# Two-layer trunk with attention, state-space, pooling and feed-forward branches

A Trainium2 kernel in Tile, and a series of changes to it. Each change is traced through the code, then its result is given.

Each of the two layers normalizes and modulates `x`, splits the result into F32R high and low tiles, and projects it on TensorE with three products per weight block. The mixer runs attention as a loop over the residues `r` and a loop over near blocks, next to a chunked state-space scan and a pooling branch; `ORDER` interleaves their steps while the code is traced. VectorE and ScalarE evacuate PSUM, which is divided into two two-bank `pa` slots and four one-bank slots of `psB`. SBUF tiles rotate through tagged pools, of which `io` has 16 slots and `p4` has 3, and some layout changes go through DRAM tiles by DMA. Tracked dependencies between tiles order the engines, and a slot is reused only after the last access to its earlier tile.

## The inputs

The reference program's inputs, by name, type and shape:

~~~text
x: float32 [1, 1024, 1024]
c: float32 [1, 1024]
positions: int32 [1, 1024]
ada_w: float32 [2, 1024, 6144]
ada_b: float32 [2, 6144]
norm1_g: float32 [2, 1024]
w_in: float32 [2, 1024, 2568]
ssd_conv_w: float32 [2, 4, 1024]
ssd_conv_b: float32 [2, 1024]
ssd_dt_bias: float32 [2, 8]
ssd_a_log: float32 [2, 8]
ssd_d: float32 [2, 8]
ssd_norm_g: float32 [2, 512]
pool_w: float32 [2, 4, 64, 64]
pool_scale: float32 [2, 256]
w_out: float32 [2, 1024, 1024]
norm2_g: float32 [2, 1024]
ffn_up: float32 [2, 1024, 5632]
ffn_conv_w: float32 [2, 3, 5632]
ffn_conv_b: float32 [2, 5632]
ffn_down: float32 [2, 2816, 1024]
final_g: float32 [1024]
~~~

## The kernel

This version passes the check below. Parts that the changes do not touch are left out, as marked.

~~~python
import math
from contextlib import ExitStack
import concourse.bass as bass
import concourse.tile as tile
from concourse import mybir
from concourse._compat import with_exitstack
F32 = mybir.dt.float32
F32R = mybir.dt.float32r
BF16 = mybir.dt.bfloat16
I32 = mybir.dt.int32
AF = mybir.ActivationFunctionType
ALU = mybir.AluOpType
AX = mybir.AxisListType
PSUM = bass.MemoryType.PSUM
T = 1024
D = 1024
L = 2
EPS = 1e-6
NFF = 22
FG = 2
NDN = 9
ADA = 2
ORDER = ("B0 a2 C0 a3 X0 a3 X1 a5 b2 z0 b2 s2 B1 b2 s4 z1 b4 s3 b3 C1 X2 X3 u0 t1 m2 u1 t1 p0 z2 t2 p1 z3 t2 o x q1 t1 q1 t1 "
         "y n1 v0 n1 v1 q6")
WP4 = 8 * 132
CUTS = ((0, 512, 1024), (0, 512, 1024), (0, 512, 1024))
_COLS = [("n1g", 8), ("n2g", 8), ("adab", 48), ("cw", 32), ("cb", 8), ("sng", 4), ("psc", 2),
         ("fw", 132), ("fb", 44), ("dsk", 4), ("dtb", 8), ("alog", 8)]
_OFF = {}
_n = 0
for _k, _w in _COLS:
    _OFF[_k] = _n
    _n += _w
NPAR = _n
CH_B = (4, 8)
CH_C = (5, 9)
CH_XS = (6, 7, 10, 11)
CH_Z = (12, 13, 14, 15)
CH_U = (16, 17)
@with_exitstack
def tile_trunk(ctx, tc, xT_d, c_d, ck_d, adas_d, pos_d, par_d, fg_d, adaw_d, win_d, wv_d, poolw_d, wout_d, up_d, down_d, down4_d,
# ... lines 42 to 46 left out
    const = ctx.enter_context(tc.tile_pool(name="const", bufs=1))
    hp = ctx.enter_context(tc.tile_pool(name="hp", bufs=16))
    iop = ctx.enter_context(tc.tile_pool(name="iop", bufs=16))
    p4p = ctx.enter_context(tc.tile_pool(name="p4p", bufs=3))
    p2p = ctx.enter_context(tc.tile_pool(name="p2p", bufs=3))
    rawp = ctx.enter_context(tc.tile_pool(name="rawp", bufs=2))
    whp = ctx.enter_context(tc.tile_pool(name="whp", bufs=4))
    wlp = ctx.enter_context(tc.tile_pool(name="wlp", bufs=4))
    smp = ctx.enter_context(tc.tile_pool(name="smp", bufs=2))
    psA = ctx.enter_context(tc.tile_pool(name="psA", bufs=2, space=PSUM))
    psB = ctx.enter_context(tc.tile_pool(name="psB", bufs=4, space=PSUM))
    drp = ctx.enter_context(tc.tile_pool(name="drp", bufs=1, space=bass.MemoryType.DRAM))
    nosync = mybir.DependencyInfo(mybir.DependencyClass.NoSync, mybir.DependencyReason.DATA)
    insync = mybir.DependencyInfo(mybir.DependencyClass.Sync, mybir.DependencyReason.DATA)
    def after(ins, dep, info=nosync):
        if dep is not None:
            tc.add_manual_dep(ins.ins, dep.ins.name, info, reason="order of the phases")
        return ins
    def ht(name):
        return hp.tile([128, T], F32R, tag="h", name=name)
    def io(name, dt=F32):
        return iop.tile([128, T], dt, tag="io", name=name)
    def p4(name, dt=F32, n=T):
        return p4p.tile([128, WP4], dt, tag="p4", name=name)[:, 0:n]
    def p2(name, tag, bufs):
        return p2p.tile([128, 512], F32, tag=tag, name=name, bufs=bufs)
    def pa(name):
        return psA.tile([128, T], F32, tag="pa", name=name)
    def pb(name, tag):
        return psB.tile([128, 512], F32, tag=tag, name=name, bufs=2 if tag == "ps" else 1)
    def sm(name, n, tag=None, bufs=None):
        return smp.tile([128, n], F32, tag=tag or name, name=name, bufs=bufs or 1)
    HALF = (slice(0, 512), slice(512, 1024))
    PARTS = [[slice(a, b) for a, b in zip(p, p[1:])] for p in CUTS]
    ident = const.tile([128, 128], F32, name="ident")
    tri = const.tile([128, 128], F32, name="tri")
    ones = const.tile([128, 128], F32, name="ones")
    neg = const.tile([128, 512], F32, name="neg")
    crow = const.tile([128, 48], F32, name="crow")
    sel = const.tile([48, 8], F32R, name="sel")
    trig = p2p.tile([128, 512], F32, tag="pt", name="trig", bufs=2)[:, 0:192].rearrange("p (i t) -> p i t", i=3)
    fg = const.tile([128, 8], F32, name="fg")
    eps = const.tile([128, 1], F32, name="eps")
    cact = const.tile([128, D], F32, name="cact")
    ccol = const.tile([128, 8], F32, name="ccol")
    par = [const.tile([128, NPAR], F32, name=f"par{l}") for l in range(L)]
    mod = [const.tile([128, 48], F32, name=f"mod{l}") for l in range(L)]
    mod2 = const.tile([128, 8], F32, name="mod2")
    acol = [const.tile([128, 16], F32, name=f"acol{l}") for l in range(L)]
# ... lines 96 to 98 left out
    posi = const.tile([128, 64], I32, name="posi")
# ... lines 100 to 103 left out
    def P(l, key, i=0, n=1):
        o = _OFF[key] + i
        return par[l][:, o:o + n]
    x = []
    for k in range(8):
        t = io(f"x{k}")
        nc.sync.dma_start(t, xT_d[k])
        x.append(t)
    ang = sm("ang", 64, tag="u1")
    kk_ = sm("angk", 64, tag="u2")
    rr = sm("angr", 64, tag="rc")
    dve.tensor_copy(ang, posi)
    dve.tensor_scalar(ang, ang, crow[:, 0:1], None, op0=ALU.mult)
    MAGIC = 1.5 * 2.0 ** 23
    dve.tensor_scalar(kk_, ang, 1.0 / (2 * math.pi), MAGIC, op0=ALU.mult, op1=ALU.add)
    dve.tensor_scalar(kk_, kk_, MAGIC, None, op0=ALU.subtract)
    C1 = 6.28125
    C2 = 0.0019350051879882812
    C3 = 2 * math.pi - C1 - C2
    dve.scalar_tensor_tensor(rr, kk_, -C1, ang, ALU.mult, ALU.add)
    dve.scalar_tensor_tensor(rr, kk_, -C2, rr, ALU.mult, ALU.add)
    dve.scalar_tensor_tensor(rr, kk_, -C3, rr, ALU.mult, ALU.add)
    PI_ = 3.1415925
    dve.tensor_scalar(rr, rr, PI_, -PI_, op0=ALU.min, op1=ALU.max)
    act.activation(trig[:, 1, :], rr, AF.Sin)
    dve.tensor_scalar(trig[:, 2, :], trig[:, 1, :], -1.0, None, op0=ALU.mult)
    dve.tensor_scalar(kk_, rr, math.pi / 2, -2 * math.pi, op0=ALU.is_gt, op1=ALU.mult)
    dve.scalar_tensor_tensor(rr, rr, math.pi / 2, kk_, ALU.add, ALU.add)
    dve.tensor_scalar(rr, rr, PI_, -PI_, op0=ALU.min, op1=ALU.max)
    act.activation(trig[:, 0, :], rr, AF.Sin)
    trig_d = drp.tile([3, 8, T], F32, name="trig_d")
    for i, t in ((0, 0), (1, 2), (2, 1)):
        nc.scalar.dma_start(trig_d[i].rearrange("f (a t) -> (f a) t", t=64), trig[:, t, :])
    act.activation(ccol, ccol, AF.Silu)
    act.activation(cact, cact, AF.Silu)
    def ada_col(l, j):
        for i in range(2):
            raw = rawp.tile([128, 528], F32, tag="raw", name="araw")
            r = raw[:, 0:512]
            nc.sync.dma_start(r, adaw_d[l, j, :, HALF[i]])
            dve.scalar_tensor_tensor(r, r, 1.0, cact[:, HALF[i]], ALU.mult, ALU.mult,
                                     accum_out=mod[l][:, j:j + 1] if i == 0 else mod2[:, j % 8:j % 8 + 1])
        if j % 8 == 7:
            s = slice(j - 7, j + 1)
            dve.tensor_tensor(mod[l][:, s], mod[l][:, s], mod2, op=ALU.add)
            ada_fin(l, j // 8, 0, 8)
    def ada_fin(l, part, k, n):
        s = slice(part * 8 + k, part * 8 + k + n)
        dve.tensor_tensor(mod[l][:, s], mod[l][:, s], P(l, "adab", part * 8 + k, n), op=ALU.add)
        if part in (1, 4):
            w = (0 if part == 1 else 8) + k
            dve.scalar_tensor_tensor(acol[l][:, w:w + n], mod[l][:, s], 1.0,
                                     P(l, "n1g" if part == 1 else "n2g", k, n), ALU.add, ALU.mult)
    def wcast(raw, n):
        hi = whp.tile([128, 528], F32R, tag="wh", name="whi")
        lo = wlp.tile([128, 528], F32R, tag="wl", name="wlo")
        act.copy(hi[:, 0:n], raw)
        dve.tensor_tensor(lo[:, 0:n], raw, hi[:, 0:n].bitcast(F32), op=ALU.subtract)
        return hi, lo
    def wload(src, n):
        return [wcast(wraw(src[:, i * n:(i + 1) * n], n), n) for i in range(2)]
    def vweights(l):
        return wload(wv_d[l, 0], 528) + wload(wv_d[l, 1], 528)
    def table(dep):
        return after(nc.scalar.preload_act_table_set("natural_log_exp_and_others"), dep)
    def rstd_from(ss_ps, n, out, tmp, tab):
        after(act.activation(out, ss_ps, AF.Ln, bias=eps, scale=1.0 / n), tab)
        act.activation(out, out, AF.Exp, scale=-0.5)
        dve.scalar_tensor_tensor(tmp, out, -0.5 / n, out, ALU.mult, ALU.mult)
        dve.scalar_tensor_tensor(tmp, ss_ps, n * EPS, tmp, ALU.add, ALU.mult)
        dve.scalar_tensor_tensor(out, tmp, 1.5, out, ALU.add, ALU.mult)
    def square_add(acc, t, first):
        if first:
            return act.activation(acc, t, AF.Square)
        sq = p2("sq", "nh", 3)[:, 0:acc.shape[-1]]
        r = act.activation(sq, t, AF.Square)
        dve.tensor_tensor(acc, acc, sq, op=ALU.add)
        return r
    def rstd(acc, n, tab):
        w = acc.shape[-1]
        ps = pb("ssps", "pt")[:, 0:w]
        mm(ps, ones, acc, start=True, stop=True)
        rs = p2("rs", "nr", 2)[:, 0:w]
        rstd_from(ps, n, rs, acc, tab)
        return rs
    def modulate(l, which, k, hs, rs, hi, lo):
        t = p2("ht", "nh", 3)[:, 0:rs.shape[-1]]
        dve.scalar_tensor_tensor(t, x[k][:, hs], acol[l][:, which * 8 + k:which * 8 + k + 1], rs, ALU.mult, ALU.mult)
        j = (24 if which else 0) + k
        shc = mod[l][:, j:j + 1]
        act.activation(hi[k][:, hs], t, AF.Identity, bias=shc)
        dve.scalar_tensor_tensor(lo[k][:, hs], t, shc, hi[k][:, hs].bitcast(F32), ALU.add, ALU.subtract)
    def htiles(name):
        t = [(ht(f"{name}h"), ht(f"{name}l")) for _ in range(8)]
        return [a for a, _ in t], [b for _, b in t]
    def gemm(ps, w, hi, lo, s, kk):
        n = len(w)
        for i in range(n):
            (wh, wl), k = w[i], kk[i]
            mm(ps, wh, hi[k][:, s], start=i == 0, stop=False)
            mm(ps, wh, lo[k][:, s], start=False, stop=False)
            mm(ps, wl, hi[k][:, s], start=False, stop=i == n - 1)
    def cols(hi, lo, n):
        return [(hi[:, k * 128:(k + 1) * 128], lo[:, k * 128:(k + 1) * 128]) for k in range(n)]
    def chunk_w(src):
        return [w for hi, lo in wload(src, 512) for w in cols(hi, lo, 4)]
    def proj_half(w, ps, hi, lo, hf):
        gemm(ps[:, HALF[hf]], w, hi, lo, HALF[hf], range(8))
    def proj(src, hi, lo, name, begun=None):
        if begun:
            w, ps = begun
        else:
            w, ps = chunk_w(src), pa(name)
            proj_half(w, ps, hi, lo, 0)
        proj_half(w, ps, hi, lo, 1)
        return ps
    def wspare(raw, p4s):
        if p4s:
            t = p4("wkeep", F32R)
            hi, lo = t[:, 0:512], t[:, 512:1024]
        else:
            hi, lo = [p2p.tile([128, 512], F32R, tag="th", name="wkeep", bufs=2)[:] for _ in range(2)]
        act.copy(hi, raw)
        dve.tensor_tensor(lo, raw, hi.bitcast(F32), op=ALU.subtract)
        return cols(hi, lo, 4)
    def wraw(src, n):
        raw = rawp.tile([128, 528], F32, tag="raw", name="wraw")
        nc.sync.dma_start(raw[:, 0:n], src)
        return raw[:, 0:n]
    hh = htiles("h1")
    acc = p4("xacc")
    for k in range(8):
        if k == 0:
            act.activation(acc, x[k], AF.Square)
        else:
            sq = p4("xsq")
            lsq = act.activation(sq, x[k], AF.Square)
            dve.tensor_tensor(acc, acc, sq, op=ALU.add)
    xtab = table(lsq)
    rs = p4("xrs")
    for hf in range(2):
        ps = pb("xps", ("pt", "po")[hf])
        mm(ps, ones, acc[:, HALF[hf]], start=True, stop=True)
        rstd_from(ps, D, rs[:, HALF[hf]], p2("xtmp", "nr", 2), xtab)
    wv0 = vweights(0)
    for hn in range(2):
# ... lines 250 to 252 left out
        for kk in range(4):
            raw = io("sraw")
            nc.sync.dma_start(raw, adas_d[hn * 4 + kk])
            for i in range(2):
# ... lines 257 to 260 left out
        for i in range(4):
            mm(col[:, i:i + 1], rsb[0:1, i * 128:(i + 1) * 128], ones[0:1, 0:1], start=True, stop=True)
        act.copy(mod[0][:, 8 + hn * 4:12 + hn * 4], col[:, 0:4])
        ada_fin(0, 1, hn * 4, 4)
        for k in range(hn * 4, hn * 4 + 4):
            raw = io("araw")
            nc.sync.dma_start(raw, adaw_d[0, k])
            dve.scalar_tensor_tensor(raw, raw, 1.0, cact, ALU.mult, ALU.mult, accum_out=mod[0][:, k:k + 1])
            ada_fin(0, 0, k, 1)
            t = p4("xt")
            act.activation(t, x[k], AF.Identity, scale=acol[0][:, k:k + 1], bias=mod[0][:, k:k + 1])
            act.copy(hh[0][k], t)
# ... lines 273 to 279 left out
    x_d = drp.tile([8, 128, T], F32, name="x_d")
    def mixer_start(l, hi, lo, wv):
        vs = [io(f"V{i}")[:].rearrange("p (b n) -> p b n", n=256) for i in range(2)]
        return {"l": l, "h": (hi, lo), "w": wv, "V": vs, "dt": sm("dtt", 64)}
    def vproj(st, blocks, tags):
        tiles = []
        for t in tags:
            if t == "pa":
                a = pa("vpa")
                tiles += [a[:, 0:264], a[:, 512:776]]
            else:
                tiles.append(pb("vps", t)[:, 0:264])
        hi, lo = st["h"]
        for k in range(8):
            wh, wl = st["w"][k // 2]
            o = (k % 2) * 264
            for ps, b in zip(tiles, blocks):
                hc = hi[k][:, b * 128:(b + 1) * 128]
                lc = lo[k][:, b * 128:(b + 1) * 128]
                mm(ps, hc, wh[:, o:o + 264], start=k == 0, stop=False)
                mm(ps, hc, wl[:, o:o + 264], start=False, stop=False)
                mm(ps, lc, wh[:, o:o + 264], start=False, stop=k == 7)
        for ps, b in zip(tiles, blocks):
            act.copy(st["V"][b // 4][:, b % 4, :], ps[:, 0:256])
            dve.tensor_tensor(st["dt"][:, b * 8:b * 8 + 8], ps[:, 256:264], P(st["l"], "dtb", 0, 8), op=ALU.add)
    def layer(l, hi, lo, end, st):
        nonlocal x
        cwh = sm("cwh", 40)
        dve.tensor_scalar(cwh, par[l][:, _OFF["cw"]:_OFF["cw"] + 40], 0.5, None, op0=ALU.mult)
        x_src = [xT_d[k] if l == 0 else x_d[k] for k in range(8)]
        cosT = io("cosT")
        sinT = io("sinT")
        for g in range(4):
            for i in range(2):
                nc.scalar.dma_start(cosT[16 * g + 8 * i:16 * g + 8 * i + 8], trig_d[0])
            nc.scalar.dma_start(sinT[16 * g:16 * g + 16], trig_d[1:3].rearrange("s f t -> (s f) t"))
        qk = [None] * 4
        def qkproj(ch):
            ps = proj(win_d[l, ch], hi, lo, f"qk{ch}", st.get(ch))
            q = io(f"qk{ch}")
            act.copy(q, ps)
            qk[ch] = q
        def rope(j):
            R, Rs = p4("R"), p4("Rs")
            at = [(t, slice(64 * h, 64 * h + 16), slice(32 * i + 16 * h, 32 * i + 16 * h + 16))
                  for i, t in enumerate(qk[2 * j:2 * j + 2]) for h in range(2)]
            for t, a, b in at:
                nc.scalar.dma_start(R[b], t[a])
            for t, a, b in at:
                for i in range(2):
                    nc.scalar.dma_start(Rs[b.start + 8 * i:b.start + 8 * i + 8], t[a.start + 8 - 8 * i:a.start + 16 - 8 * i])
            dve.tensor_tensor(R[0:64], R[0:64], cosT[0:64], op=ALU.mult)
            dve.tensor_tensor(Rs[0:64], Rs[0:64], sinT[0:64], op=ALU.mult)
            dve.tensor_tensor(R[0:64], R[0:64], Rs[0:64], op=ALU.add)
            for t, a, b in at:
                nc.scalar.dma_start(t[a], R[b])
        if l == 0:
            st = mixer_start(l, hi, lo, wv0)
            vproj(st, range(8), ("ps", "ps", "pt", "po", "pa", "pa"))
        qkproj(0)
        qkproj(1)
        if l > 0:
            vproj(st, range(4, 8), ("ps", "ps", "pt", "po"))
        Vr, dtt = st["V"], st["dt"]
        rope(0)
        qkproj(2)
        qkproj(3)
        rope(1)
        VX = io("VX")
        vx = VX[:].rearrange("p (r n) -> p r n", r=4)
        v_d = drp.tile([T, 256], F32, name=f"v_d{l}")
        for i in range(2):
            nc.scalar.dma_start(v_d[512 * i:512 * i + 512].rearrange("(b p) n -> p b n", p=128), Vr[i])
        for hh in range(2):
            heads = lambda t: t.rearrange("p (a h e) -> p a h e", h=2, e=64)[:, :, hh, :]
            nc.scalar.dma_start(heads(VX[:]), heads(v_d[256 * hh:256 * hh + 512].rearrange("(q r) n -> q (r n)", r=4)))
        def vdiag(j):
            VY = io("VY")
            vy = VY[:].rearrange("p (i r n) -> p i r n", i=2, r=4)
            for hh in range(2):
                pr = slice(64 * hh, 64 * hh + 64)
                nc.gpsimd.memset(vy[pr, :, :, 64 - 64 * hh:128 - 64 * hh], 0.0)
                for i in range(2):
                    src = v_d[512 * i * (1 - hh):512 * i * (1 - hh) + 256].rearrange("(q r) n -> q r n", r=4)
                    c = (2 * j + hh) * 64
                    nc.scalar.dma_start(vy[pr, i, :, 64 * hh:64 * hh + 64], src[:, :, c:c + 64])
            return vy
        dtsp = sm("dtsp", 64)
        u1 = sm("u1", 64)
        u2 = sm("u2", 64)
        act.activation(u1, dtt, AF.Abs)
        act.activation(u1, u1, AF.Exp, scale=-1.0)
        dve.tensor_scalar(u2, u1, 1.0, None, op0=ALU.add)
        rc = sm("rc", 64)
        dve.reciprocal(rc, u2)
        act.activation(dtsp, u2, AF.Ln)
        dve.tensor_scalar(u2, u2, -1.0, None, op0=ALU.add)
        dve.tensor_tensor(u1, u1, u2, op=ALU.subtract)
        dve.tensor_tensor(u1, u1, rc, op=ALU.mult)
        dve.tensor_tensor(dtsp, dtsp, u1, op=ALU.add)
        dve.scalar_tensor_tensor(dtsp, dtt, 0.0, dtsp, ALU.max, ALU.add)
        na = sm("na", 8)
# ... lines 382 to 385 left out
        aps = pb("acsps", "pt")
        mm(aps[:, 0:64], tri, da, start=True, stop=True)
        mm(aps[:, 64:128], ones, da, start=True, stop=True)
        acs = sm("acs", 64)
        dve.tensor_copy(acs, aps[:, 0:64])
        cdec = sm("cdec", 64)
        act.activation(cdec, aps[:, 64:128], AF.Exp)
        dts = sm("dts", 64, tag="u1")
        dve.tensor_tensor(dts, aps[:, 64:128], acs, op=ALU.subtract)
        act.activation(dts, dts, AF.Exp)
        acs3 = acs[:].rearrange("p (b h) -> p b h", h=8)
        zt = smp.tile([128, 8, 16], F32R, tag="zt", name="zt", bufs=1)
# ... lines 398 to 400 left out
        acsT = smp.tile([48, 512], F32R, tag="acsT", name="acsT", bufs=1)
# ... lines 402 to 409 left out
        def stack(j):
            q, k = qk[2 * j], qk[2 * j + 1]
            qq = [io(f"qq{h}", F32R) for h in range(2)]
            kk = [io(f"kk{h}", F32R) for h in range(2)]
            ql = [io(f"ql{h}", F32R) for h in range(2)]
            rows = (slice(0, 64), slice(64, 128))
            for h in range(2):
                a, b = rows[h], rows[1 - h]
                act.copy(kk[h][a], k[a])
                act.copy(qq[h][a], q[a])
                act.copy(qq[h][b], q[a])
                dve.tensor_tensor(kk[h][b], k[a], kk[h][a].bitcast(F32), op=ALU.subtract)
                for c in (a, b):
                    dve.tensor_tensor(ql[h][c], q[a], qq[h][c].bitcast(F32), op=ALU.subtract)
            return qq, kk, ql
        def softmax(S, spans, stats, P):
            nm = sm("nm", 4, bufs=3)
            for c, (a, b, m, mx, ls) in enumerate(spans):
                dve.tensor_tensor_reduce(P[:, a:b], S[:, a:b], neg[:, m:m + b - a], 1.0, -3e38, ALU.add, ALU.max, mx)
            nv = nm[:, 0:len(spans)]
            dve.tensor_scalar(nv if len(stats.shape) == 2 else nv.rearrange("p (t h) -> p t h", h=2), stats, -0.125, None,
                              op0=ALU.mult)
            for c, (a, b, m, mx, ls) in enumerate(spans):
                act.activation(P[:, a:b], P[:, a:b], AF.Exp, bias=nm[:, c:c + 1], scale=0.125, accum_out=ls)
        def attention(j):
            qq, kk, ql = stack(j)
            vy = vdiag(j)
            OF, OT, OL = p4("OF", n=WP4), p4("OT", n=WP4), p4("OL", n=WP4)
            of = OF.rearrange("p (r t c) -> p r t c", r=4, t=2)
            ot = OT.rearrange("p (b c) -> p b c", b=8)
            ol = OL.rearrange("p (b c) -> p b c", b=8)
            qc = [t[:].rearrange("p (t q r) -> p t r q", t=2, r=4) for t in qq]
            kc = [t[:].rearrange("p (q r) -> p r q", r=4) for t in kk]
            lc = [t[:].rearrange("p (t q r) -> p t r q", t=2, r=4) for t in ql]
            for r in range(4):
                S = pb("S", "ps")
                P = p2("P", "pm", 2)
                spans = []
                for t, (o, n) in enumerate(((0, 64), (128, 192))):
                    for hh in range(2):
                        a = o + n * hh
                        mm(S[:, a:a + n], qc[hh][:, t, r, :], kc[hh][:, r, 0:n], start=True, stop=False)
                        mm(S[:, a:a + n], lc[hh][:, t, r, :], kc[hh][:, r, 0:n], start=False, stop=True)
                        spans.append((a, a + n, 256 + 64 * t, of[:, r, t, 128 + hh:129 + hh], of[:, r, t, 130 + hh:131 + hh]))
                softmax(S, spans, of[:, r, :, 128:130], P)
                tp = pb("PTp", "pt")
                for c, b in enumerate((0, 256, 128, 384)):
                    nc.tensor.transpose(tp[:, c * 128:c * 128 + 128], P[:, b:b + 128], ident)
                PT = p2("PT", "pt", 2)
                act.copy(PT, tp)
                O = pb("O", "po")
                mm(O[:, 0:128], PT[:, 0:128], vy[:, 0, r, :], start=True, stop=True)
                mm(O[:, 128:256], PT[:, 128:256], vy[:, 1, r, :], start=True, stop=False)
                for hh in range(2):
                    c = (2 * j + hh) * 64
                    mm(O[:, 128 + 64 * hh:192 + 64 * hh], PT[:, 256 + 128 * hh:384 + 128 * hh], vx[:, r, c:c + 64],
                       start=False, stop=hh == 1)
                act.copy(of[:, r, :, 0:128], O[:, 0:256].rearrange("p (t c) -> p t c", t=2))
                yield
            o_d = drp.tile([T, 132], F32, name=f"o_d{l}{j}")
            for t in range(2):
                nc.scalar.dma_start(o_d[512 * t:512 * t + 512].rearrange("(q r) c -> q r c", r=4), of[:, :, t, :])
            nc.scalar.dma_start(ot, o_d[:].rearrange("(b p) c -> p b c", p=128))
            for i in range(8):
                k0, n = max(i - 1, 0) * 128, min(i + 1, 2) * 128
                qs = slice(i * 128, i * 128 + 128)
                S = pb("S", "ps")
                P = p2("P", "pm", 2)
                spans = []
                for hh in range(2):
                    a = n * hh
                    mm(S[:, a:a + n], qq[hh][:, qs], kk[hh][:, k0:k0 + n], start=True, stop=False)
                    mm(S[:, a:a + n], ql[hh][:, qs], kk[hh][:, k0:k0 + n], start=False, stop=True)
                    spans.append((a, a + n, 256 - n, ol[:, i, 128 + hh:129 + hh], ol[:, i, 130 + hh:131 + hh]))
                softmax(S, spans, ol[:, i, 128:130], P)
# ... lines 485 to 487 left out
                PT = p2("PT", "pt", 2)
                act.copy(PT[:, 0:2 * n], tp[:, 0:2 * n])
                O = pb("O", "po")
# ... lines 491 to 499 left out
            M = sm("M", 16).rearrange("p (b h) -> p b h", h=2)
            W = sm("W", 32).rearrange("p (i b h) -> p i b h", i=2, h=2)
            Z = sm("Z", 32).rearrange("p (i b h) -> p i b h", i=2, h=2)
            parts = (ol, ot)
            dve.tensor_tensor(M, ol[:, :, 128:130], ot[:, :, 128:130], op=ALU.max)
            for i, o in enumerate(parts):
                dve.tensor_tensor(W[:, i], o[:, :, 128:130], M, op=ALU.subtract)
            act.activation(W, W, AF.Exp, scale=0.125)
            for i, o in enumerate(parts):
                dve.tensor_tensor(Z[:, i], o[:, :, 130:132], W[:, i], op=ALU.mult)
            dve.tensor_tensor(M, Z[:, 0], Z[:, 1], op=ALU.add)
            dve.reciprocal(M, M)
            for i, o in enumerate(parts):
                dve.tensor_tensor(W[:, i], W[:, i], M, op=ALU.mult)
                ov = o[:, :, 0:128].rearrange("p b (h e) -> p b h e", h=2)
                dve.tensor_tensor(ov, ov, W[:, i].unsqueeze(3).to_broadcast([128, 8, 2, 64]), op=ALU.mult)
            oT[j] = io(f"oT{j}")
            for hf in range(2):
                bs = slice(4 * hf, 4 * hf + 4)
                dve.tensor_tensor(ol[:, bs, 0:128], ol[:, bs, 0:128], ot[:, bs, 0:128], op=ALU.add)
                tp = pb("oTp", "pt")
# ... lines 521 to 523 left out
        def convsilu(ch, cc, name):
            ps = proj(win_d[l, ch], hi, lo, name)
            acc = io(name)
            act.activation(acc, ps, AF.Identity, bias=cwh[:, 32 + cc:33 + cc], scale=cwh[:, 24 + cc:25 + cc])
            for s in (1, 2, 3):
                w = cwh[:, (3 - s) * 8 + cc:(3 - s) * 8 + cc + 1]
                dve.scalar_tensor_tensor(acc[:, s:T], ps[:, 0:T - s], w, acc[:, s:T], ALU.mult, ALU.add)
            for hf in range(2):
                th = p2("th", "th", 2)
                act.activation(th, acc[:, HALF[hf]], AF.Tanh)
                dve.scalar_tensor_tensor(acc[:, HALF[hf]], th, 1.0, acc[:, HALF[hf]], ALU.add, ALU.mult)
            return acc
        def zsilu(j):
            ps = proj(win_d[l, CH_Z[j]], hi, lo, f"z{j}")
            z = io(f"z{j}")
            for hf in range(2):
                hs = HALF[hf]
                th = p2("th", "th", 2)
                act.activation(th, ps[:, hs], AF.Tanh, scale=0.5)
                dve.scalar_tensor_tensor(z[:, hs], th, 1.0, ps[:, hs], ALU.add, ALU.mult)
            return z
        def ssd_chunk(g, c, Bt, Ct, xs, H):
            cs = slice(c * 128, (c + 1) * 128)
            h4 = slice(g * 4, g * 4 + 4)
            pr = pb("pr", "ps")
            mm(pr[:, 0:128], Bt[:, cs], Ct[:, cs], start=True, stop=True)
            nc.tensor.transpose(pr[:, 128:256], Bt[:, cs], ident)
            for j in range(2):
                nc.tensor.transpose(pr[:, 256 + j * 128:384 + j * 128], xs[j][:, cs], ident)
            cb = smp.tile([128, 256], F32, tag="cb", name="cb", bufs=2)
            dve.tensor_tensor(cb[:, 0:128], pr[:, 0:128], tri, op=ALU.mult)
            act.copy(cb[:, 128:256], pr[:, 128:256])
            xd = smp.tile([128, 2, 4, 64], F32, tag="xd", name="xd", bufs=2)
            p4h = pr[:, 256:512].rearrange("p (h e) -> p h e", h=4)
            dve.tensor_tensor(xd[:, 0], p4h, dt3[:, c, h4].unsqueeze(2).to_broadcast([128, 4, 64]), op=ALU.mult)
            bc = pb("bc", "ps")
            r0, rc_ = 32 * (c // 4), slice((c % 4) * 128, (c % 4) * 128 + 128)
            for h in range(4):
                mm(bc[:, h * 128:(h + 1) * 128], sel[r0:r0 + 16, g * 4 + h:g * 4 + h + 1].to_broadcast([16, 128]),
                   acsT[r0:r0 + 16, rc_], start=True, stop=True)
            bc4 = bc[:].rearrange("p (j h n) -> p j h n", j=2, h=2)
            E = p2("E", "nr", 2)
# ... lines 566 to 578 left out
            if c < 7:
# ... lines 580 to 582 left out
                Hn = smp.tile([128, 256], F32, tag="H", name=f"H{g}", bufs=2)
# ... lines 584 to 607 left out
        def ssd_norm(g):
            Y = xs[2 * g:2 * g + 2]
# ... lines 610 to 620 left out
        def split(src, h_, l_, halves=(0, 1)):
            for hf in halves:
                act.copy(h_[:, HALF[hf]], src[:, HALF[hf]])
                dve.tensor_tensor(l_[:, HALF[hf]], src[:, HALF[hf]], h_[:, HALF[hf]].bitcast(F32), op=ALU.subtract)
            return h_, l_
        def pool_in(cc):
            ps = proj(win_d[l, CH_U[cc]], hi, lo, f"u{cc}")
            u = io(f"u{cc}")
            act.copy(u, ps)
            return u
        def pool(cc, u):
            s = p4("ps0")
            act.copy(s[:, 0:1], u[:, 0:1])
            dve.tensor_tensor(s[:, 1:T], u[:, 1:T], u[:, 0:T - 1], op=ALU.add)
            def dbl(src, w, p0):
                o = p4("ps1")
                act.copy(o[p0:128, 0:w], src[p0:128, 0:w])
                dve.tensor_tensor(o[p0:128, w:T], src[p0:128, w:T], src[p0:128, 0:T - w], op=ALU.add)
                return o
# ... lines 640 to 655 left out
            pw = smp.tile([128, 128], F32, tag="pw", name="pw", bufs=1)
# ... lines 657 to 667 left out
        def ssd(g):
            H = None
            for c in range(8):
                H = ssd_chunk(g, c, Bt[g], Ct[g], xs[2 * g:2 * g + 2], H)
                yield
# ... lines 673 to 687 left out
        def take(it, n):
            for _ in range(n):
                next(it, None)
# ... lines 691 to 716 left out
        def first_up():
            for cc in (0, NFF):
                begun.append((chunk_w(up_d[l, cc]), pa("up0")))
                proj_half(*begun[-1], h2, l2, 0)
# ... lines 721 to 724 left out
        def upconv(cc, name):
            ps = proj(up_d[l, cc], h2, l2, name, begun.pop(0) if begun else None)
            acc = p4(name)
            act.activation(acc, ps, AF.Identity, bias=P(l, "fb", cc), scale=P(l, "fw", 88 + cc))
            for s in (1, 2):
                dve.scalar_tensor_tensor(acc[:, s:T], ps[:, 0:T - s], P(l, "fw", (2 - s) * 44 + cc), acc[:, s:T],
                                         ALU.mult, ALU.add)
            return acc
# ... lines 733 to 750 left out
    def accum(ps, n, hs, gcol, l):
        dve.scalar_tensor_tensor(x[n][:, hs], ps, mod[l][:, gcol + n:gcol + n + 1], x[n][:, hs],
                                 ALU.mult, ALU.add)
    def acc_ps():
        cnt_[0] += 1
        return pb("dn", ("ps", "ps", "po")[cnt_[0] % 3])
    def accum_pair(src, m, gcol, l):
        mh, ml = zip(*m)
        w = wload(src[0], 512) + wload(src[1], 512)
        for n in range(8):
            wh, wl = w[n // 2]
            ws = [(wh[:, o:o + 128], wl[:, o:o + 128]) for o in ((n % 2) * 128, 256 + (n % 2) * 128)]
            for hs in HALF:
                ps = acc_ps()
                gemm(ps, ws, mh, ml, hs, range(2))
                accum(ps, n, hs, gcol, l)
    def wquad(src, n, kept):
        raw = wraw(src[n], 512)
        return wspare(raw, n < 7) if kept and n > 3 else cols(*wcast(raw, 512), 4)
    def accum_quad(src, m, gcol, l):
        mh, ml = zip(*m)
        for n in range(8):
            w = wquad(src, n, False)
            ps = pa("dq")
            for hs in HALF:
                gemm(ps[:, hs], w, mh, ml, hs, range(4))
            dve.scalar_tensor_tensor(x[n], ps, mod[l][:, gcol + n:gcol + n + 1], x[n], ALU.mult, ALU.add)
            yield
# ... lines 779 to 800 left out
    def final(k, hs, rs):
        t = x[k][:, hs]
        dve.scalar_tensor_tensor(t, t, fg[:, k:k + 1], rs, ALU.mult, ALU.mult)
        nc.sync.dma_start(out_d[k, :, hs], t)
    st = {}
    for l in range(L):
        if l + 1 < L:
            nxt, nst = [], {}
            def mod1(k, hs, rs):
                if not nxt:
                    nxt.extend(htiles("h1"))
                modulate(l + 1, 0, k, hs, rs, *nxt)
            def first_mixer():
                n = l + 1
                nst.update(mixer_start(n, *nxt, vweights(n)))
                vproj(nst, range(4), ("pa", "pa"))
                for ch in range(2):
                    w = [c for i in range(2) for c in wspare(wraw(win_d[n, ch, :, HALF[i]], 512), ch + i < 2)]
                    nst[ch] = (w, pa("qk0"))
                    proj_half(*nst[ch], *nxt, 0)
                for k in range(8):
                    nc.scalar.dma_start(x_d[k], x[k])
            layer(l, *hh, (PARTS[1], mod1, first_mixer), st)
            hh, st = nxt, nst
        else:
            layer(l, *hh, (PARTS[2], final, None), st)
_OUT = "out_dram"
def _constants():
    import numpy as np
    m = np.zeros((2, 128, 1024), np.float32)
    m[0, :, 0:128] = np.eye(128, dtype=np.float32)
    i = np.arange(128)
    m[0, :, 128:256] = (i[:, None] <= i[None, :]).astype(np.float32)
    d = 128 + i[:, None] - np.arange(256)[None, :]
    n = ((d >= 0) & (d <= 128)).astype(np.float64)
    n += (d >= 0) & (d <= 512) & (d % 4 == 0)
    n += (d >= 0) & (d % 16 == 0)
    fars = []
    for t, w in ((0, 64), (1, 192)):
        q, k = 128 * t + i[:, None], np.arange(w)[None, :]
        c = (q - k <= 128).astype(np.float64) + ((q - k) % 4 == 0)
        fars.append(np.where(q // 32 - k // 32 >= 2, c, 0.0))
    n = np.concatenate([n] + fars, 1)
    m[1, :, 0:512] = np.where(n > 0, 8.0 * np.log(np.maximum(n, 1.0)), -1e30)
    r = np.zeros((128, 48), np.float32)
    f = 500000.0 ** (-np.arange(0, 16, 2, dtype=np.float64) / 16)
    r[:, 0] = f.astype(np.float32)[i // 16]
    r[:48, 8:16] = (np.arange(48)[:, None] % 8 == np.arange(8)[None, :])
    for c in range(2):
        for g in range(2):
            w = (2, 4, 8, 16)[2 * c + g]
            r[64 * g:64 * g + 64, 16 + 16 * c:32 + 16 * c] = 1.0 / np.minimum(np.arange(1, 17), w)
    return m, r
def layout(i):
    import numpy as np
    a = {k: np.asarray(v) for k, v in i.items()}
    con = np.ascontiguousarray
    o = {}
    o["xT"] = con(a["x"][0].T.reshape(8, 128, T))
    o["c"] = con(a["c"])
    o["ck"] = con(a["c"].reshape(8, 128).T)
    o["adas"] = con(a["ada_w"][0][:, 1024:2048].reshape(4, 2, 128, 2, 512).transpose(3, 0, 2, 1, 4)).reshape(8, 128, 1024)
    o["pos"] = con(np.tile(a["positions"].reshape(16, 64), (8, 1)))
    def col(v, n):
        return v.reshape(n, 128).T
    par = np.empty((L, 128, NPAR), np.float32)
    for l in range(L):
        put = lambda k, v: par[l].__setitem__((slice(None), slice(_OFF[k], _OFF[k] + v.shape[1])), v)
        put("n1g", col(a["norm1_g"][l], 8))
        put("n2g", col(a["norm2_g"][l], 8))
# ... lines 871 to 874 left out
        put("psc", col(a["pool_scale"][l], 2))
        put("fw", col(a["ffn_conv_w"][l], 132))
        put("fb", col(a["ffn_conv_b"][l], 44))
        put("dsk", col(np.repeat(a["ssd_d"][l], 64), 4))
        put("dtb", np.broadcast_to(a["ssd_dt_bias"][l], (128, 8)))
        put("alog", np.broadcast_to(a["ssd_a_log"][l], (128, 8)))
    o["par"] = par
    o["fg"] = con(col(a["final_g"], 8))
    o["adaw"] = con(a["ada_w"].reshape(L, D, 48, 128).transpose(0, 2, 3, 1))
    w = a["w_in"]
    q0, k0, v0, u0 = 1800, 2056, 2312, 1544
    st = [q0, k0, q0 + 128, k0 + 128, 1024, 1280, 512, 640, 1152, 1408, 768, 896, 0, 128, 256, 384, u0, u0 + 128]
    cols = np.concatenate([np.arange(s, s + 128) for s in st])
    kn = lambda m, n: m.reshape(L, 8, 128, n, 128).transpose(0, 3, 2, 1, 4)
    o["win"] = con(kn(w[:, :, cols], 18)).reshape(L, 18, 128, 1024)
    vcol = np.concatenate([np.arange(v0, v0 + 256), np.arange(1536, 1544)])
    o["wv"] = con(w[:, :, vcol].reshape(L, 2, 4, 128, 264).transpose(0, 1, 3, 2, 4)).reshape(L, 2, 128, 1056)
    pw = np.zeros((L, 2, 128, 128), np.float32)
    for g in range(4):
        s = slice(64 * (g % 2), 64 * (g % 2) + 64)
        pw[:, g // 2, s, s] = a["pool_w"][:, g]
    o["poolw"] = pw
    two = lambda m, n: con(m.reshape(L, n, 2, 128, 2, 2, 256).transpose(0, 1, 4, 3, 5, 2, 6)).reshape(L, n, 2, 128, 1024)
    four = lambda m, n: con(m.reshape(L, n, 4, 128, 8, 128).transpose(0, 1, 4, 3, 2, 5)).reshape(L, n, 8, 128, 512)
    o["wout"] = con(four(a["w_out"], 2)[:, ::-1])
    two = lambda m, n: con(m.reshape(L, n, 2, 128, 2, 2, 256).transpose(0, 1, 4, 3, 5, 2, 6)).reshape(L, n, 2, 128, 1024)
    o["up"] = con(kn(a["ffn_up"], 44)).reshape(L, 44, 128, 1024)
    dn = a["ffn_down"]
    o["down"] = two(con(dn[:, 0:NDN * FG * 128]), NDN)
# ... lines 904 to 906 left out
def kernel(**inputs):
    import concourse.bacc as _bacc
    from concourse.bass_utils import run_bass_kernel_spmd as _run
    nc = _bacc.Bacc("TRN2", target_bir_lowering=False, num_devices=1)
    arrays, args = {}, []
    for name, v in layout(inputs).items():
        arrays[f"in_{name}"] = v
        args.append(nc.dram_tensor(f"in_{name}", v.shape, mybir.dt.from_np(v.dtype), kind="ExternalInput").ap())
    args.append(nc.dram_tensor(_OUT, (8, 128, T), F32, kind="ExternalOutput").ap())
    with tile.TileContext(nc) as tc:
        tile_trunk(tc, *args)
    r = _run(nc, [arrays], core_ids=[0])
    import numpy as np
    return np.ascontiguousarray(r.results[0][_OUT].reshape(D, T).T)[None]
~~~

## The check

Each version is built for the chip and then run in the instruction-level simulator with its race detector on. The run must end, and the outputs must be finite and agree with the reference within bounds. A version can fail by a data race (a PSUM bank conflict among them), a semaphore race, a deadlock, NaN or inf, wrong values, a read of memory that it has not written, or a refusal by the build. The simulator fills memory that was never written with NaN and refuses most reads of bytes that still belong to an earlier tile. Tile gives a tile its slot at its first write; tiles of one tag take their slots in the order in which the code first writes them, while other ready work may be reordered; a deadlock over slots is found when the kernel is built.

## Change 1, to the kernel above

~~~diff
--- before.py
+++ after.py
@@ -20,7 +20,7 @@
 FG = 2
 NDN = 9
 ADA = 2
-ORDER = ("B0 a2 C0 a3 X0 a3 X1 a5 b2 z0 b2 s2 B1 b2 s4 z1 b4 s3 b3 C1 X2 X3 u0 t1 m2 u1 t1 p0 z2 t2 p1 z3 t2 o x q1 t1 q1 t1 "
+ORDER = ("B0 a2 C0 a3 X0 a3 X1 a5 z0 b2 s2 B1 b4 s4 z1 b4 s3 b3 C1 X2 X3 u0 t1 m2 u1 t1 p0 z2 t2 p1 z3 t2 o x q1 t1 q1 t1 "
          "y n1 v0 n1 v1 q6")
 WP4 = 8 * 132
 CUTS = ((0, 512, 1024), (0, 512, 1024), (0, 512, 1024))
~~~

The change rewrites ORDER so that the first two `b2` entries before and after `z0` become one, and the `b2` after `B1` becomes `b4`. Two things are to be checked: whether every `io` and `p4` tile, in the new order of first writes, finds a slot whose earlier tile can be released, and whether the `b` steps still finish `attention(1)` before its `oT` is read.

`b2` starts `attention(1)` with at most eleven live `io` tiles: `V0`, `V1`, `VX`, `qk2`, `qk3`, `oT0`, `B0`, `C0`, `xs0`, `xs1` and now `z0`. `stack` first-writes `kk0`, `qq0`, `ql0`, `kk1`, `qq1`, which makes 16. `ql1` takes the slot of `qk3`, whose last read, into `kk[h][b]`, needs only held tiles. `VY` takes that of `qk2`, last read for `ql1`.

`B1` meets 16 held tiles again. Steps `r` = 2 and 3 of the following `b4` take only `p2`, `sm` and `psB` tiles, so they can run ahead of it. They hold the last printed reads of `vx` and `vy`, so `B1` and `z1` get those slots. `zsilu` and `convsilu` take no `p4` tile, so `OF`, `OT`, `OL` keep their order.

The `b` counts were 2 + 2 + 2 + 4 + 3 = 13 and are now 2 + 4 + 4 + 3 = 13. `b3` and everything behind it stand where they stood, so the generator has been resumed 13 times before `C1`, and `oT[1]` is filled at the same point.

Verdict: it passes the check.

Result: the version passed the check.

## Change 2, to the kernel above

~~~diff
--- before.py
+++ after.py
@@ -131,9 +131,10 @@
     dve.scalar_tensor_tensor(rr, rr, math.pi / 2, kk_, ALU.add, ALU.add)
     dve.tensor_scalar(rr, rr, PI_, -PI_, op0=ALU.min, op1=ALU.max)
     act.activation(trig[:, 0, :], rr, AF.Sin)
-    trig_d = drp.tile([3, 8, T], F32, name="trig_d")
-    for i, t in ((0, 0), (1, 2), (2, 1)):
-        nc.scalar.dma_start(trig_d[i].rearrange("f (a t) -> (f a) t", t=64), trig[:, t, :])
+    trig_d = drp.tile([2, 8, 2, T], F32, name="trig_d")
+    for i, s, t in ((0, 0, 0), (0, 1, 0), (1, 0, 2), (1, 1, 1)):
+        nc.scalar.dma_start(trig_d[i, :, s].rearrange("f (a t) -> f a t", t=64), trig[:, t, :])
+    rope_d = drp.tile([128, T], F32, name="rope_d")
     act.activation(ccol, ccol, AF.Silu)
     act.activation(cact, cact, AF.Silu)
     def ada_col(l, j):
@@ -307,12 +308,15 @@
         cwh = sm("cwh", 40)
         dve.tensor_scalar(cwh, par[l][:, _OFF["cw"]:_OFF["cw"] + 40], 0.5, None, op0=ALU.mult)
         x_src = [xT_d[k] if l == 0 else x_d[k] for k in range(8)]
-        cosT = io("cosT")
-        sinT = io("sinT")
-        for g in range(4):
+        rt = io("rt")
+        if l == 0:
             for i in range(2):
-                nc.scalar.dma_start(cosT[16 * g + 8 * i:16 * g + 8 * i + 8], trig_d[0])
-            nc.scalar.dma_start(sinT[16 * g:16 * g + 16], trig_d[1:3].rearrange("s f t -> (s f) t"))
+                for g in range(4):
+                    p = 64 * i + 16 * g
+                    nc.scalar.dma_start(rt[p:p + 16], trig_d[i].rearrange("f s t -> (f s) t"))
+            nc.scalar.dma_start(rope_d, rt)
+        else:
+            nc.scalar.dma_start(rt, rope_d)
         qk = [None] * 4
         def qkproj(ch):
             ps = proj(win_d[l, ch], hi, lo, f"qk{ch}", st.get(ch))
@@ -320,19 +324,16 @@
             act.copy(q, ps)
             qk[ch] = q
         def rope(j):
-            R, Rs = p4("R"), p4("Rs")
-            at = [(t, slice(64 * h, 64 * h + 16), slice(32 * i + 16 * h, 32 * i + 16 * h + 16))
-                  for i, t in enumerate(qk[2 * j:2 * j + 2]) for h in range(2)]
-            for t, a, b in at:
-                nc.scalar.dma_start(R[b], t[a])
-            for t, a, b in at:
+            R = p4("R")
+            at = [(qk[2 * j + i][48:80], 32 * i) for i in range(2)]
+            for t, p in at:
+                nc.scalar.dma_start(R[p:p + 32], t)
                 for i in range(2):
-                    nc.scalar.dma_start(Rs[b.start + 8 * i:b.start + 8 * i + 8], t[a.start + 8 - 8 * i:a.start + 16 - 8 * i])
-            dve.tensor_tensor(R[0:64], R[0:64], cosT[0:64], op=ALU.mult)
-            dve.tensor_tensor(Rs[0:64], Rs[0:64], sinT[0:64], op=ALU.mult)
-            dve.tensor_tensor(R[0:64], R[0:64], Rs[0:64], op=ALU.add)
-            for t, a, b in at:
-                nc.scalar.dma_start(t[a], R[b])
+                    nc.scalar.dma_start(R[64 + p + i:96 + p:2], t[1 - i::2])
+            dve.tensor_tensor(R, R, rt, op=ALU.mult)
+            dve.tensor_tensor(R[0:64], R[0:64], R[64:128], op=ALU.add)
+            for t, p in at:
+                nc.scalar.dma_start(t, R[p:p + 32])
         if l == 0:
             st = mixer_start(l, hi, lo, wv0)
             vproj(st, range(8), ("ps", "ps", "pt", "po", "pa", "pa"))
@@ -884,7 +885,9 @@
     w = a["w_in"]
     q0, k0, v0, u0 = 1800, 2056, 2312, 1544
     st = [q0, k0, q0 + 128, k0 + 128, 1024, 1280, 512, 640, 1152, 1408, 768, 896, 0, 128, 256, 384, u0, u0 + 128]
-    cols = np.concatenate([np.arange(s, s + 128) for s in st])
+    pair = np.arange(16).reshape(2, 8).T.reshape(16)
+    rot = np.concatenate([np.arange(16, 64), pair, 64 + pair, np.arange(80, 128)])
+    cols = np.concatenate([s + (rot if i < 4 else np.arange(128)) for i, s in enumerate(st)])
     kn = lambda m, n: m.reshape(L, 8, 128, n, 128).transpose(0, 3, 2, 1, 4)
     o["win"] = con(kn(w[:, :, cols], 18)).reshape(L, 18, 128, 1024)
     vcol = np.concatenate([np.arange(v0, v0 + 256), np.arange(1536, 1544)])
~~~

The change reorders the q and k columns in `layout`, builds one table `rt` kept in `rope_d`, and makes `rope` work on rows 48 to 79 through a single `R`. Two things are to be checked: whether the row order given by `rot` matches the cosine and signed sine rows of `rt`, and whether the strided DMAs fill `R[64:128]` with each row's rotation partner.

`pair` is 0, 8, 1, 9, up to 7, 15. `rot` puts it at rows 48 to 63 for head 0 and, with 64 added, at rows 64 to 79 for head 1. In each group of 16, row 2f holds dimension f and row 2f+1 holds f+8. `trig_d[0]` carries the cosine at both `s`; `trig_d[1]` carries minus sine at `s` = 0 and plus sine at `s` = 1. `"f s t -> (f s) t"` keeps `s` innermost, so `rt[0:64]` repeats each cosine on two rows and `rt[64:128]` alternates the signs, in four groups of 16 each. Layer 1 reads `rope_d`, which depends on layer 0's write.

For `p` = 0 and 32, even rows of `R[64 + p:96 + p]` receive `t[1::2]` and odd rows `t[0::2]`, 16 rows each, so all 32 are filled with partners. After the product and the add, row 2f is x_f cos − x_(f+8) sin and row 2f+1 is x_(f+8) cos + x_f sin. Both `q` and `k` carry the same permutation inside each 64-row head, so the score products are unchanged.

Verdict: it passes the check.

Result: the version passed the check.

## Change 3, on top of change 1

~~~diff
--- before.py
+++ after.py
@@ -345,8 +345,9 @@
         qkproj(2)
         qkproj(3)
         rope(1)
-        VX = io("VX")
+        VX, VY = io("VX"), io("VY")
         vx = VX[:].rearrange("p (r n) -> p r n", r=4)
+        vy = VY[:].rearrange("p (i r j e) -> p i r j e", i=2, r=4, j=2)
         v_d = drp.tile([T, 256], F32, name=f"v_d{l}")
         for i in range(2):
             nc.scalar.dma_start(v_d[512 * i:512 * i + 512].rearrange("(b p) n -> p b n", p=128), Vr[i])
@@ -884,7 +885,9 @@
     w = a["w_in"]
     q0, k0, v0, u0 = 1800, 2056, 2312, 1544
     st = [q0, k0, q0 + 128, k0 + 128, 1024, 1280, 512, 640, 1152, 1408, 768, 896, 0, 128, 256, 384, u0, u0 + 128]
-    cols = np.concatenate([np.arange(s, s + 128) for s in st])
+    pair = np.arange(16).reshape(2, 8).T.reshape(16)
+    rot = np.concatenate([np.arange(16, 64), pair, 64 + pair, np.arange(80, 128)])
+    cols = np.concatenate([s + (rot if i < 4 else np.arange(128)) for i, s in enumerate(st)])
     kn = lambda m, n: m.reshape(L, 8, 128, n, 128).transpose(0, 3, 2, 1, 4)
     o["win"] = con(kn(w[:, :, cols], 18)).reshape(L, 18, 128, 1024)
     vcol = np.concatenate([np.arange(v0, v0 + 256), np.arange(1536, 1544)])
~~~

The change creates an `io` tile `VY` with a view `vy` beside `VX`, and reorders the q and k columns in `layout` through `rot`. Two things are to be checked: whether the added `VY` leaves the `io` slots and the `vy` used in `attention` correct, and whether the rows that `rope` reads from `qk` hold the rotary dimensions in the order it expects.

`VY` at the new line is never written: its only use there is the view `vy`. A tile gets its slot at its first write, so this one takes none of the 16. Inside `attention`, `vy = vdiag(j)` binds a local name, so the matmuls into `O` read the tile that `vdiag` fills. This place changes nothing.

`rope` still takes rows `64 * h` to `64 * h + 16` of each `qk` tile and pairs a row with the one 8 away. With `rot`, rows 0 to 15 hold dimensions 16 to 31 of head 0, and its dimensions 0 to 15 sit at rows 48 to 63. Head 0 therefore has dimensions rotated that should pass through, and its rotary ones left unrotated.

For head 1, rows 64 to 79 hold 0, 8, 1, 9, and so on. Row 64, dimension 0, is paired with row 72, dimension 4, instead of dimension 8, and row 65, dimension 8, gets the frequency of index 1 instead of 0. Sharing the permutation keeps `q` and `k` aligned but does not undo this. The scores are wrong in both layers, and so is the output.

Verdict: it gives wrong values.

Result: the version gave wrong values.

~~~text
output 0 (1, 1024, 1024): relative error 1.683e-01 (under 2e-2 is asked for); farthest at (0, 953, 1005): -22.115732192993164 for -37.0877685546875
~~~

## Change 4, on top of change 2

~~~diff
--- before.py
+++ after.py
@@ -885,9 +885,7 @@
     w = a["w_in"]
     q0, k0, v0, u0 = 1800, 2056, 2312, 1544
     st = [q0, k0, q0 + 128, k0 + 128, 1024, 1280, 512, 640, 1152, 1408, 768, 896, 0, 128, 256, 384, u0, u0 + 128]
-    pair = np.arange(16).reshape(2, 8).T.reshape(16)
-    rot = np.concatenate([np.arange(16, 64), pair, 64 + pair, np.arange(80, 128)])
-    cols = np.concatenate([s + (rot if i < 4 else np.arange(128)) for i, s in enumerate(st)])
+    cols = np.concatenate([np.arange(s, s + 128) for s in st])
     kn = lambda m, n: m.reshape(L, 8, 128, n, 128).transpose(0, 3, 2, 1, 4)
     o["win"] = con(kn(w[:, :, cols], 18)).reshape(L, 18, 128, 1024)
     vcol = np.concatenate([np.arange(v0, v0 + 256), np.arange(1536, 1544)])
~~~

The change removes `pair` and `rot` from `layout`, so that every chunk of `win` takes its 128 columns in consecutive order. Two things are to be checked: whether `qk[...][48:80]` holds the rotary dimensions of both heads in the row order of `rt`, and whether the swap of odd and even rows into `R[64:128]` brings each dimension its rotation partner.

`qk[2 * j + i][48:80]` is the slice that `rope` rotates, and `cols` now lists `np.arange(s, s + 128)` for every chunk. Rows 0 to 63 are then dimensions 0 to 63 of head 0, and rows 64 to 127 those of head 1. The slice holds dimensions 48 to 63 of head 0 and 0 to 15 of head 1. For head 0 the rotation falls on dimensions that should pass through, while its rotary dimensions 0 to 15, at rows 0 to 15, are never touched.

`R[64 + p + i:96 + p:2]` takes `t[1 - i::2]`, so each row's partner is its neighbour. In head 1 that pairs dimension 0 with 1 and 2 with 3, where the rotation needs 0 with 8 and 1 with 9. `rt` repeats each frequency on two adjacent rows, so dimension 1 gets frequency 0, and dimension 8 gets frequency 4 instead of 0.

Both heads of every pair receive a wrong position term in `q` and `k`, in both layers. The softmax weights follow it, and the output has wrong values.

Verdict: it gives wrong values.

Result: the version gave wrong values.

~~~text
output 0 (1, 1024, 1024): relative error 1.695e-01 (under 2e-2 is asked for); farthest at (0, 51, 584): -19.071311950683594 for -2.185542345046997
~~~
